# A change to a kernel

A Trainium2 kernel in raw Bass. Each change is traced through the code before it is run; then its result is given, and at the end why.

## The inputs

From the reference program:

~~~python
D_MODEL = 2048
BATCH = 1
SEQ = 256
DEPTH = 4
GRID_W = 64
CTX_LEN = 256
N_MIXERS = 3
EPS = 1e-6
F_GROUPS = 4
M_HEADS = 8
M_DQK = D_MODEL // (2 * M_HEADS)
M_DV = D_MODEL // M_HEADS
M_QK = M_HEADS * M_DQK
M_V = M_HEADS * M_DV
M_CHUNK = 64
M_IN = 2 * M_QK + 3 * M_V + 4 * M_HEADS
A_HEADS = 16
A_KV = 4
A_HD = 128
A_GROUP = A_HEADS // A_KV
A_Q = A_HEADS * A_HD
A_KVW = A_KV * A_HD
A_IN = 2 * A_Q + 2 * A_KVW
A_BLOCK = 128
A_ROT_AXIS = A_HD // 2
ROPE_THETA = 10000.0
N_FNET = (DEPTH + 2) // 3
N_MLSTM = (DEPTH + 1) // 3
N_ATTN = DEPTH // 3
DEPTH_2 = 1
N_HEADS = 16
HEAD_DIM = 64
N_KV = 4
HEADS_PER_KV = N_HEADS // N_KV
ATTN_WIDTH = N_HEADS * HEAD_DIM
KV_WIDTH = N_KV * HEAD_DIM
N_NSA_BRANCHES = 3
CMP_BLOCK = 32
CMP_STRIDE = 16
CMP_HIDDEN = 4 * HEAD_DIM
SEL_BLOCK = 64
N_SEL = 16
N_FORCED_LOCAL = 2
WINDOW = 512
Q_CHUNK = 32
FORCE_BONUS = 1e4
NEG_INF = -1e30
ROPE_THETA_2 = 500000.0
ROPE_DIM = HEAD_DIM // 4
HEAD_OUT_WIDTH = D_MODEL // N_HEADS
def setup_inputs(seed=0):
    out = dict(first_inputs(seed))
    for name, value in second_inputs(seed + 1).items():
        if name != "x":
            out[name + "_2"] = value
    return out
def setup_inputs(seed=0):
    import zlib
    import numpy as np
    out = dict(_drawn_inputs(seed))
    spreads = {}
    factors = {'norm_g': 3.314,
     'mlstm_hn': 8.0,
     'attn_qn': 8.0,
     'attn_kn': 8.0,
     'q_norm_g_2': 8.0,
     'k_norm_cmp_g_2': 8.0,
     'k_norm_slc_g_2': 8.0,
     'k_norm_swa_g_2': 8.0,
     'cmp_pos_emb_k_2': 8.0,
     'cmp_pos_emb_v_2': 6.128,
     'b_router_group_2': 8.0,
     'b_router_expert_2': 5.835}
    for name, (base, spread) in spreads.items():
        noise = np.random.default_rng([zlib.crc32(name.encode()), seed]).standard_normal(out[name].shape)
        drawn = base * np.exp(spread * noise) if base else spread * noise
        out[name] = __import__('jax').numpy.asarray(drawn.astype(out[name].dtype))
    for name, factor in factors.items():
        out[name] = (out[name] * factor).astype(out[name].dtype)
    return out
~~~

## The kernel

This version passes the check below. Parts that the changes do not touch are left out, as marked.

~~~python
import numpy as np
import concourse.bass as bass
from concourse import mybir
from contextlib import ExitStack
F32 = mybir.dt.float32
I32 = mybir.dt.int32
F32R = mybir.dt.float32r
BF16 = mybir.dt.bfloat16
ALU = mybir.AluOpType
ACT = mybir.ActivationFunctionType
AX = mybir.AxisListType.X
EPS = 1e-6
NB = 16
# ... lines 14 to 17 left out
NAR = 10272
R, NP = 5, 3
NS = 12
NADA = 256
NG0 = 4
GP = 8
GC = GP // 4
# ... lines 25 to 27 left out
class Ledger:
    def __init__(self):
        self.known, self.now = {}, {}
    def up(self, sig, *names):
        sig.n += sig.step
        for name in names:
            self.now.setdefault(name, []).append((sig.sem, sig.n))
        return sig.sem, sig.step
    def at(self, *names):
        return [t for name in names for t in self.known[name]] if self.known else []
# ... lines 38 to 40 left out
    def last(self, sig):
        return [(sig.sem, sig.n)]
class Once:
    def __init__(self, engine):
        self.engine, self.seen = engine, {}
    def wait_ge(self, *tokens):
        for group in tokens:
            for sem, value in group:
                if value > self.seen.get(id(sem), 0):
                    self.seen[id(sem)] = value
                    self.engine.wait_ge(sem, value)
# ... lines 52 to 59 left out
def _program(nc, I, out, stack):
    def sb(name, shape, dt=F32):
        return stack.enter_context(nc.sbuf_tensor(name, shape, dt))
    def sig(name, step=1):
        return Sig(stack.enter_context(nc.semaphore(name)), step)
    XD = nc.dram_tensor("xd", (NB, 128, 512), F32, kind="Internal").ap()
    XT = nc.dram_tensor("xtok", (256, 2048), F32, kind="Internal").ap()
    HH_ = sb("HTH", [128, NB, 512], F32R)
    HL_ = sb("HTL", [128, NB, 512], F32R)
    YT = sb("YT", [128, NB, 512])
    WR = sb("WR", [128, R, 1024])
    WH = sb("WH", [128, NP, 1024], F32R)
    WL = sb("WL", [128, NP, 1024], F32R)
    SCB = sb("SCB", [128, 2, 2048])
    JUNK = sb("JUNK", [128, 768])
    AR = sb("AR", [128, NAR])
    MOD = sb("MOD", [128, 4, 48, 2])
    ADAB = sb("ADAB", [128, 4, 48])
    NG = sb("NG", [128, 4, 16])
# ... lines 79 to 86 left out
    M_CS = sb("M_CS", [128, 552], F32R)
    RT = sb("RT", [128, 4])
    psum = [stack.enter_context(nc.psum_tensor(f"PS{i}", [128, 512], F32)) for i in range(8)]
    mm_done, hi_done, act_done = sig("mm_done"), sig("hi_done"), sig("act_done")
# ... lines 91 to 97 stand in the diff
    x_landed = [sig(f"x{i}_landed", 16) for i in range(4)]
    const_landed = {n: sig(f"const_{n}_landed", 16) for n in (
        "ident", "first", "gains", "c2", "ct0", "ct3", "mlstm", "attn", "masks", "pos", "nsa_c", "who", "w2", "kc",
        "vc", "ks", "kw", "r_w", "moe")}
    row_landed = [sig(f"row{t}_landed", 16) for t in range(5)]
    part_landed = [sig(f"part{b}_landed", 16) for b in range(4)]
    every = [mm_done, hi_done, act_done, lo_done, dve_done, ada_done, pool_done,
             x_stored, out_stored, *w_landed, *adap_landed, *adal_landed, *adaw_landed, *x_landed, *const_landed.values(), *row_landed, *part_landed]
    L = Ledger()
    place = {}
    plan = {"src": [], "split": [], "raw": {}, "slots": [], "slot": [], "before": {}, "held": {}, "first": {},
            "slot4": {}, "ada": [], "sp": [], "ring": None, "done": False, "ready": False}
    SQR = [AR[:, NAR - 512 * (i + 1):NAR - 512 * i] for i in range(2)]
    MOR = [AR[:, NAR - 1024 + 256 * i:NAR - 768 + 256 * i] for i in range(4)]
    RS = AR[:, NAR - 1536:NAR - 1024]
# ... lines 113 to 118 left out
        at = [0]
# ... lines 120 to 217 left out
    HF, LF = (x[:].rearrange("p b t -> p (b t)") for x in (HH_, HL_))
# ... lines 219 to 258 left out
        at = (0, 6144, 0, 2048)[s] + n * c
        return HF[:, at:at + n], LF[:, at:at + n]
    def hidden(s, x):
        n = 2 * slots_of(s)
        if (s, x) == (1, 0):
            hi, lo = M_CS[:, 0:256], M_CS[:, 256:512]
        else:
            at = (4096, 4096 - 256, 6144, 7168)[s] + n * x
            hi, lo = HF[:, at:at + n], LF[:, at:at + n]
# ... lines 268 to 284 left out
    def F_ORDER(tag):
# ... lines 286 to 290 left out
        gates = [(kind, n) for n in range(NB) for kind in ("gate", "mul")]
        return [*(("dft", g) for g in range(4)), ("mix", 0), *gates[0:8], ("mix", 1), *gates[8:16], ("mix", 2),
                *gates[16:24], *(("gate", n) for n in range(12, 16)), ("split", 12), ("mix", 3),
# ... lines 294 to 296 left out
    def f_ab(tag, g, tb):
        if tag == 0:
# ... lines 299 to 304 stand in the diff
    def ahead(job):
        s = plan[job][-1]
        if s < plan["first"]["moe"] <= s + NP:
            return plan["first"]["moe"]
        for n in range(s + 1, s + NP):
            if n < len(plan["split"]) and plan["split"][n] - plan["split"][n - 1] > 2:
# ... lines 311 to 313 left out
        return plan["slot"][p] if plan["slot"] else 0
    c2 = SML[:, 0:32]
# ... lines 316 to 322 stand in the diff
    LATER = {}
    for k, place_ in enumerate(SHARES[:20]):
        at = sum(map(len, LATER.values()))
        LATER[place_] = range(64 + at, 64 + at + (3 if k < 16 else 2))
    N1 = 64 // GP
    ENDS = [next(k for k, x in enumerate(SHARES) if GP * c + GP - 1 in LATER.get(x, ())) for c in range(N1, 2 * N1 - 1)]
    TURNS = {SHARES[k + 1]: N1 + i for i, k in enumerate(ENDS)}
    MODS = {SHARES[k + 2]: N1 + i for i, k in enumerate(ENDS)}
    def late_rows(c):
# ... lines 332 to 339 stand in the diff
        return 0 if s == DFT0 else 2 if s < 17 else (s + 2) % NP
    def part_of(W, s):
        if s in GATES0:
            return W[:, 2, 512 * (GATES0.index(s) % 2):512 * (GATES0.index(s) % 2) + 512]
        return W[:, ws(s), :]
# ... lines 345 to 351 left out
    def tensor_program(e):
        w = Once(e)
        held = {}
        turn = {"acc": 0, "wrk": 0}
        kept, resting = [], []
        def bank(b, job):
            if b in held:
                w.wait_ge(L.at(("free", held[b])))
            held[b] = job
            place[job] = psum[b]
            return psum[b]
        def acc(job, keep=False):
# ... lines 364 to 372 left out
        def weights(job, sources, raw=False):
# ... lines 374 to 387 left out
        def project(job, sources, n, rhs, ready, between=(), bank_of=acc):
# ... lines 389 to 391 left out
            for q, s in enumerate(numbers):
                wh = WH[:, ws(s), :].rearrange("p (k n) -> p k n", k=8)
                wl = WL[:, ws(s), :].rearrange("p (k n) -> p k n", k=8)
                w.wait_ge(L.at(("lo", s)))
# ... lines 396 to 402 left out
                i.then_inc(*L.up(mm_done, ("used", s), *([("full", job)] if c == K - 1 else [])))
# ... lines 404 to 406 left out
        def two_projects(jobs, sources, tag, cols):
            a, b = cols
            banks = [acc(job)[:, 0:b - a] for job in jobs]
            for q in range(2):
                for ps, job, source in zip(banks, jobs, sources):
                    s = weights(job, [source[q]])[q]
                    wh = WH[:, ws(s), :].rearrange("p (k n) -> p k n", k=8)
                    wl = WL[:, ws(s), :].rearrange("p (k n) -> p k n", k=8)
# ... lines 415 to 422 left out
        def hproject(job, src, tag, cols=ALL):
            a, b = cols
            project(job, halves(src), b - a, lambda c: (HH_[:, c, a:b], HL_[:, c, a:b]), ("h", tag))
        def high(tag, c, tb=None):
# ... lines 427 to 440 left out
        def kproject(tag, jobs, sources, cols, ready="h", between=()):
# ... lines 442 to 444 left out
            def columns(q, s, ms):
                wh = WH[:, ws(s), :].rearrange("p (k n) -> p k n", n=512)
                wl = WL[:, ws(s), :].rearrange("p (k n) -> p k n", n=512)
# ... lines 448 to 469 left out
            for q, s in enumerate(weights(("first", tag), [sources[n] for n in range(8)])):
                wh = WH[:, ws(s), :].rearrange("p (k n) -> p k n", n=512)
                wl = WL[:, ws(s), :].rearrange("p (k n) -> p k n", n=512)
# ... lines 473 to 491 left out
        def tproject(job, sources, tag, cols, bank_of=acc, between=()):
# ... lines 493 to 495 left out
            for q, piece in enumerate([p for src in sources for p in halves(src)]):
                s = weights(job, [piece])[q]
                wh = WH[:, ws(s), :].rearrange("p (k n) -> p k n", n=512)
                wl = WL[:, ws(s), :].rearrange("p (k n) -> p k n", n=512)
# ... lines 500 to 516 left out
        def keep_warm(ps, n):
            for _ in range(n):
                e.matmul(ps[:, 0:128], IDN[:], IDN[:], start=True, stop=True)
# ... lines 520 to 523 left out
        def sums_of(tag, n, bank_of, rows_of=None):
# ... lines 525 to 536 left out
            i.then_inc(*L.up(mm_done, ("full", ("stat", tag))))
# ... lines 538 to 540 left out
        def rows_from(tag, n, bank_of):
            ps = bank_of(("rs", tag))
            w.wait_ge(L.at(("rt", tag)))
            for tb in range(n // 128):
                i = e.matmul(ps[:, 128 * tb:128 * tb + 128], RT[:, tb:tb + 1].to_broadcast([128, 128]), IDN[:],
                             start=True, stop=True)
            i.then_inc(*L.up(mm_done, ("full", ("rs", tag))))
# ... lines 548 to 557 left out
        def outproject(src, tag, cols, sq=None, first=0):
# ... lines 559 to 586 left out
        def shares(c, pieces, bank_of):
            for m in pieces:
                half, kind, q = m // 8, m // 4 % 2, m % 4
                wa = share(GP * c + m).rearrange("p (k n) -> p k n", k=4)
                ps = place[("adr", c)] if m else bank_of(("adr", c))
                w.wait_ge(L.at(("adap", GP * c + m)))
                for k in range(4):
                    at = 32 * (4 * q + k) + (0 if kind else 2)
                    i = e.matmul(ps[32 * k:32 * k + 32, 256 * half:256 * half + 256], S2Q[:, at:at + 32], wa[:, k, :],
                                 start=m == 0, stop=m == GP - 1)
                i.then_inc(*L.up(mm_done, ("adap_used", GP * c + m), *([("full", ("adr", c))] if m == GP - 1 else [])))
        def turn_share(c, bank_of):
            ps = bank_of(("adt", c))
            w.wait_ge(L.at(("adrow", c), "first"))
# ... lines 601 to 606 stand in the diff
            t = slice(128 * tb, 128 * tb + 128)
            for k in ks:
                c, o = 4 * g + k, ps[:, 256 * (k // 2):256 * (k // 2) + 256]
                w.wait_ge(L.at(("h", tag, c)))
                e.matmul(o, HH_[:, c, t], wh[:, k, :], start=k % 2 == 0, stop=False)
                e.matmul(o, HH_[:, c, t], wl[:, k, :], start=False, stop=False)
                i = e.matmul(o, HL_[:, c, t], wh[:, k, :], start=False, stop=k % 2 == 1)
# ... lines 614 to 620 stand in the diff
            left = []
            def some_shares(n):
                for _ in range(n):
                    c, m = left.pop(0)
                    shares(c, [m], side(c))
            def burst(n):
                return lambda: some_shares(n)
            def chunk(c, then={}):
                s = GATES0[c]
                wh, wl = part_of(WH, s), part_of(WL, s)
                w.wait_ge(L.at(("lo", s), ("h", 0, c)))
                for k, ps in enumerate(gates):
                    b = slice(128 * k, 128 * k + 128)
                    e.matmul(ps[:], wh[:, b], HH_[:, c, :], start=c == 0, stop=False)
                    e.matmul(ps[:], wh[:, b], HL_[:, c, :], start=False, stop=False)
                    i = e.matmul(ps[:], wl[:, b], HH_[:, c, :], start=False, stop=c == 15)
                    names = ([("full", ("gate", 0, k))] if c == 15 else []) + (
                        [("used", s)] if k == NG0 - 1 else [])
                    if names:
# ... lines 640 to 672 stand in the diff
                some_shares(4)
                transform(g, 1)
                turn_share(u + 1, side(u + 1))
                transform(g, 2)
                some_shares(4)
# ... lines 678 to 680 left out
                chunk(2 * u + 3)
            chunk(14)
            transform(3, 0)
            transform(3, 1)
            chunk(15)
# ... lines 686 to 701 stand in the diff
            def dft(g):
                banks = [(acc if g < 2 else wrk)(("dft", tag, g, tb)) for tb in tbs]
                s = weights(("dft", tag), [I["dft_d"]] if g == 0 else [])[0]
                if g == 0:
                    wh, wl = (W[:, ws(s), :].rearrange("p (k n) -> p k n", n=256) for W in (WH, WL))
                    w.wait_ge(L.at(("lo", s)))
                    first_piece(tag, 0, [ps[:, 0:256] for ps in banks], lambda part, k, m, x: (x, (wh, wl)[part][:, k, :]),
                                lambda H, c, m: H[:, c, 128 * tbs[m]:128 * tbs[m] + 128], lambda c, m: high(tag, c, tbs[m]), 1)
                for tb, ps in zip(tbs, banks):
                    i = halved(ps, s, tag, g, tb, range(0 if g else 2, 4))
                    i.then_inc(*L.up(mm_done, ("full", ("dft", tag, g, tb)),
# ... lines 713 to 880 left out
                def at():
                    turn_keys(g)
                    turn_keys(g + 1)
# ... lines 884 to 1075 left out
        def moe():
# ... lines 1077 to 1131 left out
            def gate_up(s, x, between):
                banks = [acc(("gu", s, x, i)) for i in range(len(TILES[s]))]
                for q in range(8):
                    n = weights(("gu", s, x), [lambda r, q=q: I["e_gu"][bass.DynSlice(r[s] * 32 + (8 * x + q), 1)]])[q]
                    wh = WH[:, ws(n), :].rearrange("p (k n) -> p k n", n=512)
                    wl = WL[:, ws(n), :].rearrange("p (k n) -> p k n", n=512)
                    w.wait_ge(L.at(("lo", n)))
                    for i, ps in enumerate(banks):
                        t = slice(128 * i, 128 * i + 128)
                        for k in range(2):
                            c = 2 * q + k
                            hi, lo = rows_at(s, c)
# ... lines 1144 to 1150 left out
            def down(s, between):
                banks = {}
                for q, (b, x) in enumerate(down_order(s)):
                    n = weights(("dn", s),
                                [lambda r, b=b, x=x: I["e_d"][bass.DynSlice(r[s] * 16 + (4 * b + x), 1)]])[q]
                    wh = WH[:, ws(n), :].rearrange("p (k n) -> p k n", n=512)
                    wl = WL[:, ws(n), :].rearrange("p (k n) -> p k n", n=512)
                    if x == 0:
                        banks[b] = [acc(("dn", s, b, i)) for i in range(len(TILES[s]))]
                    hi, lo = hidden(s, x)
                    w.wait_ge(L.at(("lo", n)), L.at(("hs", s, x)))
# ... lines 1162 to 1168 left out
                    m.then_inc(*L.up(mm_done, ("used", n), *([("full", ("dn", s, b))] if x == 3 else [])))
# ... lines 1170 to 1179 left out
            i.then_inc(*L.up(mm_done, ("full", ("stat", "nsa"))))
# ... lines 1181 to 1212 left out
        moe()
        plan["done"] = True
# ... lines 1215 to 1222 stand in the diff
                    return
                loaded[0] += 1
                if before:
                    w.wait_ge(L.at(before))
                s = plan["slot"][p]
                e.dma_start(WR[:, s, 0:width(p)], plan["src"][p]).then_inc(*L.up(w_landed[s], ("w", p)))
        def cut_to(n):
            while cut[0] < min(n, len(plan["split"])):
                s = cut[0]
                cut[0] += 1
                p = plan["split"][s]
                w.wait_ge(L.at(("w", p)))
                w.wait_ge(L.at(*(("used", n_) for n_ in users_before(s))))
                e.activation(part_of(WH, s), place_of(plan["slot"][p])[:, 0:width(s)], ACT.Copy, scale=1.0).then_inc(
                    *L.up(hi_done, ("hi", s)))
                if s:
                    load_pieces(plan["split"][s - 1])
# ... lines 1240 to 1244 left out
        def root(tag, n):
            ps = place[("stat", tag)]
            w.wait_ge(L.at(("full", ("stat", tag))))
            if tag in (0, 1, 2):
                w.wait_ge(L.at(("table", tag)))
            e.activation(RT[:, 0:n // 128], ps[:, 0:n // 128], ACT.Sqrt, bias=EPSC[:], scale=1.0 / 2048).then_inc(
                *L.up(act_done, ("root", tag), *([] if tag == 3 else [("free", ("stat", tag))])))
            if tag == 3:
                e.activation(RT[:, 2:4], ps[:, 2:4], ACT.Sqrt, bias=EPSS[:], scale=1.0 / 2048).then_inc(
                    *L.up(act_done, ("root", tag), ("free", ("stat", tag))))
        def modnorm(tag, before, cols, free):
            root(before, cols[1] - cols[0])
            cut_to(plan["first"][tag] + NP - 1)
            for j in range(NB):
# ... lines 1259 to 1261 left out
                for i, ((a, b), v) in enumerate(segments(cols)):
                    m = len(segments(cols)) * j + i
                    mo = MOR[m % 4][:, 0:b - a]
                    sh = MOD[:, tag, j, v:v + 1]
                    w.wait_ge(L.at(("mo", tag, m), mod(tag, 0, j)), L.at(*free))
                    e.activation(HH_[:, j, a:b], mo, ACT.Identity, bias=sh, scale=1.0).then_inc(
                        *L.up(act_done, ("hh", tag, m)))
                    if on_pool(cols, j, v):
                        w.wait_ge(L.last(act_done))
                        e.activation(mo, mo, ACT.Identity, bias=sh, scale=1.0).then_inc(
                            *L.up(act_done, ("mo2", tag, m)))
        def load_shares(place_):
            for n in LATER.get(place_, ()):
# ... lines 1275 to 1302 stand in the diff
            for n in range(NG0):
                gate(("gate", 0, n), 512, F_TMP[n % 2], [("gated", 0, n - 2)] if n >= 2 else [])
# ... lines 1305 to 1307 left out
        def square(tag, n, cols, src_cols=None):
# ... lines 1309 to 1312 left out
            if tag == 3:
                w.wait_ge(L.at("ge"))
                e.activation(SQR[n % 2][:, 256:512], YT[:, n, 256:512], ACT.Square, scale=GE[:, n:n + 1]).then_inc(
                    *L.up(act_done, ("sq", tag, n)))
            if n == NB - 1 and tag in (0, 1):
                e.activation(SQR[n % 2][:, 0:256], YT[:, n, a:a + 256], ACT.Square, scale=1.0).then_inc(
                    *L.up(act_done, ("sqh", tag)))
                w.wait_ge(L.at(("x", tag, n)))
                e.activation(SQR[n % 2][:, 256:512], YT[:, n, a + 256:b], ACT.Square, scale=1.0).then_inc(
                    *L.up(act_done, ("sq", tag, n)))
                return
            e.activation(SQR[n % 2][:, 0:b - a], YT[:, n, a:b], ACT.Square, scale=1.0).then_inc(
                *L.up(act_done, ("sq", tag, n)))
        def split_y(tag, n, cols, free):
            a, b = cols
            w.wait_ge(L.at(("y", tag, n)), L.at(*free))
            e.activation(HH_[:, n, a:b], YT[:, n, a:b], ACT.Copy, scale=1.0).then_inc(
                *L.up(act_done, ("yh", tag, n)))
        def outproject(tag, sq, free):
            w.wait_ge(L.at(*free))
            lag = 1
            for n in range(NB + lag):
# ... lines 1335 to 1344 left out
                if tag == "nsa" and n == 14:
                    e.activation(E_RT, EPSC[:].to_broadcast([128, 2]), ACT.Sqrt, scale=1.0).then_inc(*L.up(act_done))
                if tag in (0, 1, 2) and n == 14:
                    e.activation(RT[:, 0:1], EPSC[:], ACT.Sqrt, scale=1.0).then_inc(*L.up(act_done, ("table", tag)))
                if tag == "nsa" and n == NB:
                    w.wait_ge(L.at(("full", ("stat", "nsa"))), L.last(act_done))
                    e.activation(E_RT, place[("stat", "nsa")][:, 0:2], ACT.Sqrt, bias=EPSC[:], scale=1.0 / 2048).then_inc(
# ... lines 1352 to 1354 left out
        def rows_out(j):
            w.wait_ge(L.at(("full", ("tx", j)), ("full", ("po", 15))))
            e.activation(TX[:, :, 128 * j:128 * j + 128], place[("tx", j)][:, 0:256].rearrange("p (t n) -> p t n", t=2),
                         ACT.Copy, scale=1.0).then_inc(*L.up(act_done, ("rowx", j), ("free", ("tx", j))))
        def gate(job, n, tmp, free):
            ps = place[job]
            w.wait_ge(L.at(("full", job)), L.at(*free))
# ... lines 1362 to 1373 stand in the diff
            w.wait_ge(L.at(("full", ("dft", tag, g, tb))))
            e.activation(s[:, 0:1], ps[:, 0:1], ACT.Copy, scale=1.0).then_inc(*L.up(act_done, ("ab", tag, g)))
            e.activation(d, ps[:, 256:512], ACT.Copy, scale=1.0).then_inc(
# ... lines 1377 to 1381 left out
        def spread_in(v, q):
            w.wait_ge(L.at(("full", ("sc", v, q))))
            e.activation(SCB[:, v, 512 * q:512 * q + 512], place[("sc", v, q)][:], ACT.Copy, scale=1.0).then_inc(
# ... lines 1385 to 1390 stand in the diff
            tbs = list(range(a0 // 128, b0 // 128))
            if tag == 0:
# ... lines 1393 to 1395 left out
            for kind, n in F_ORDER(tag):
# ... lines 1397 to 1399 left out
                elif kind == "mix":
                    for i in range(2):
# ... lines 1402 to 1406 left out
                        e.activation(F_Q[i][:, 0:ns, 1:128], ps[:, 0:256 * ns].rearrange("p (s t) -> p s t", s=ns)[:, :, 129:256],
                                     ACT.Copy, scale=MSK[:] if i == 0 else 1.0).then_inc(
# ... lines 1409 to 1427 left out
        def mlstm():
# ... lines 1429 to 1443 left out
            def q_(h):
# ... lines 1445 to 1449 left out
                e.activation(M_QK[h % 2][:, 0, :], place[("q", h)][:], ACT.Copy, scale=ASC).then_inc(
# ... lines 1451 to 1513 left out
        def attn():
# ... lines 1515 to 1577 left out
            def turned(h):
# ... lines 1579 to 1788 left out
        def moe():
# ... lines 1790 to 1815 left out
            def split(s, x):
# ... lines 1817 to 1847 left out
    def vector_program(e):
# ... lines 1849 to 1854 left out
        def tt(o, a, b, op, *names):
            e.tensor_tensor(o, a, b, op).then_inc(*done(*names))
# ... lines 1857 to 1860 left out
        def stt(o, a, s, b, op0, op1, *names):
            e.scalar_tensor_tensor(out=o, in0=a, scalar=s, in1=b, op0=op0, op1=op1).then_inc(*done(*names))
        def copy(o, a, *names):
            e.tensor_copy(o, a).then_inc(*done(*names))
# ... lines 1865 to 1869 left out
        def cut_to(n):
            while cut[0] < min(n, len(plan["split"])):
                s = cut[0]
                cut[0] += 1
                order("cut", s)
                w.wait_ge(L.at(("hi", s)))
                e.tensor_tensor(part_of(WL, s), place_of(plan["slot"][plan["split"][s]])[:, 0:width(s)],
                                part_of(WH, s).bitcast(F32), ALU.subtract).then_inc(
                    *L.up(lo_done, ("lo", s), ("wfree", plan["split"][s])))
# ... lines 1879 to 1900 left out
        def ada_finish(l, part, b0, b1):
# ... lines 1902 to 1905 left out
            for v in both(l, p.start):
                m = MOD[:, l, p, v]
                w.wait_ge(L.last(ada_done))
                e.tensor_tensor(m, m, ADAB[:, l, p], ALU.add).then_inc(*L.up(ada_done, name))
# ... lines 1910 to 1913 left out
        def bg(n):
            for _ in range(n):
                if todo:
                    l, part, b, half = todo.pop(0)
# ... lines 1918 to 1922 left out
        def settle(l, part, b=15):
# ... lines 1924 to 1928 left out
        def rstd(before, n):
            w.wait_ge(L.at(("root", before)))
            recip(RT[:, 0:n // 128], RT[:, 0:n // 128], ("rt", before))
            return place[("rs", before)]
        def mod_of(c):
            l, g = divmod(c, N1)
            turned = place[("adt", c)][:, 0:GP].rearrange("p (b j) -> p b j", j=4)
            bias = lambda b: ADAB[:, l, b].rearrange("p (b a) -> p b a", a=1).to_broadcast([128, GC, 2])
            p, q = slice(GC * g, GC * g + GC), slice(16 + GC * g, 16 + GC * g + GC)
            w.wait_ge(L.at(("full", ("adt", c))))
            tt(MOD[:, l, q, :], turned[:, :, 2:4], bias(q), ALU.add)
            tt(MOD[:, l, p, :], turned[:, :, 0:2], bias(p), ALU.add, ("mod", l, 0, g), ("free", ("adt", c)))
            w.wait_ge(L.last(dve_done))
# ... lines 1942 to 1947 stand in the diff
            w.wait_ge(L.at(("odds", tag, g, tb)))
# ... lines 1949 to 1957 stand in the diff
                stt(HL_[:, j, a:b], MOR[m % 4], MOD[:, 0, j, v:v + 1], HHF[:, j, a:b], ALU.add, ALU.subtract,
                    ("h", 0, j), ("hm", 0, m))
# ... lines 1960 to 1980 stand in the diff
                    transformed(0, u // 2 - 1, 1)
                cut_to(GATES0[2 * u + 1] + 1 if u else 4)
                if u % 2 == 0 and u:
                    transformed(0, u // 2 - 1, 2)
# ... lines 1985 to 1991 stand in the diff
            for tb in range(2, 4):
                transformed(0, 3, tb)
            cut_to(17 + NP)
        def modnorm(tag, before, cols):
            settle(tag, 1 if tag < 3 else 2)
            rs = rstd(before, cols[1] - cols[0])
            segs = segments(cols)
            late = []
            w.wait_ge(L.at(("full", ("rs", before))))
            def low(m, j, a, b, v):
                if on_pool(cols, j, v):
                    return
                w.wait_ge(L.at(("hh", tag, m)))
                stt(HL_[:, j, a:b], MOR[m % 4][:, 0:b - a], MOD[:, tag, j, v:v + 1], HHF[:, j, a:b], ALU.add,
                    ALU.subtract, ("h", tag, j), ("hm", tag, m))
            for j in range(NB):
# ... lines 2008 to 2010 left out
                w.wait_ge(L.at(mod(tag, 1, j)))
# ... lines 2012 to 2024 left out
        def gate(job, dst, tmp, *names):
# ... lines 2026 to 2038 left out
        def outproject(tag, cols):
# ... lines 2040 to 2042 left out
            for n in range(NB):
# ... lines 2044 to 2066 left out
                for (a, b), v in segments(cols):
                    if tag == "nsa":
                        g = 0.5
                    else:
                        w.wait_ge(L.at(("mod", tag, 2, n // 8) if tag == 0 else ("mod", tag, 2)))
# ... lines 2072 to 2091 left out
        w.wait_ge(L.at("tc2", "c2"))
        stt(SML[:, 32:64], SML[:, 32:64], 1.0, c2, ALU.add, ALU.mult)
        w.wait_ge(L.last(dve_done), L.at("const"))
# ... lines 2095 to 2104 stand in the diff
            if tag == 0:
                first_norm()
            else:
# ... lines 2108 to 2311 left out
        def attn():
# ... lines 2313 to 2384 left out
            def turned(h):
# ... lines 2386 to 2467 left out
            def low(j):
                if j % 2 == 0:
                    w.wait_ge(L.at(("hh", tag, j)))
                    hi, lo = dst(j)
                    tt(lo, MOR[j % 4], hi, ALU.subtract, ("h", tag, j), ("hm", tag, j))
# ... lines 2473 to 2791 left out
        def moe():
# ... lines 2793 to 2912 left out
            def rows_in(s, p):
                n = slots_of(s)
                w.wait_ge(L.at(("xh", s, 2 * p), ("xh", s, 2 * p + 1)))
                for i in range(2):
                    c = 2 * p + i
                    hi, lo = rows_at(s, c)
# ... lines 2919 to 2929 left out
            def split(s, x):
                n = slots_of(s)
                ps = place[("ht", s, x)][:, 0:2 * n].rearrange("p (b t) -> p b t", b=2)
                hi, lo = hidden(s, x)
# ... lines 2934 to 2944 left out
            late = {0: [late_0], 1: [late_1], 2: [indices, addresses], 3: [late_2], 4: [late_3], 5: [late_4], 6: [late_5]}
            left = []
# ... lines 2947 to 2978 left out
    def gpsimd_program(e):
# ... lines 2980 to 3030 left out
        def gainnorm(tag, dst):
            for j in range(1, NB, 2):
                w.wait_ge(L.at(("hh", tag, j)))
                hi, lo = dst(j)
                e.tensor_tensor(lo, MOR[j % 4], hi, ALU.subtract).then_inc(*done(("h", tag, j), ("hm", tag, j)))
        def nsa():
# ... lines 3037 to 3054 left out
            def spread(i):
                w.wait_ge(L.at(("kr", 2 + i), ("mv", i)))
                for par in range(2):
                    for half in range(2):
                        e.dma_start(N_KD[i][64 * half:64 * half + 64, par::2, :],
                                    N_KR[i][64 * par:64 * par + 64, :, :]).then_inc(
                            *L.up(const_landed[("ks", "kw")[i]], ("kd", i)))
# ... lines 3062 to 3119 left out
    def sync_program(e):
        w = Once(e)
        at = [plan["split"][plan["first"][3]], 0]
# ... lines 3123 to 3125 left out
        def load_pieces(limit=len(plan["src"])):
            while at[0] < limit:
                p = at[0]
                before = plan["before"][p]
                if before and before not in passed or p >= moe_first and not group:
                    return
                at[0] += 1
                if before:
                    w.wait_ge(L.at(before))
                s = plan["slot"][p]
                source = plan["src"][p]
                if p >= moe_first:
                    source = source(group).rearrange("a p n -> (a p) n") if plan["ready"] else None
                e.dma_start(place_of(s), source).then_inc(*L.up(w_landed[s], ("w", p)))
        def load_ada(limit):
# ... lines 3141 to 3155 stand in the diff
        for n in range(64):
            load_share(n)
        load_ada(2)
        old = {0: None, 1: 0, 3: 2, "nsa": "fin"}
        for kind, *x in plan["sp"]:
# ... lines 3161 to 3183 left out
            elif kind == "reload":
# ... lines 3185 to 3191 left out
                e.dma_start(YT[:, n, a:b], source[n, :, a:b]).then_inc(*L.up(x_landed[n % 4], ("xr", tag, n)))
            else:
                tag, n, (a, b) = x
                w.wait_ge(L.at(("x", tag, n)))
                e.dma_start(XD[n, :, a:b], YT[:, n, a:b]).then_inc(*L.up(x_stored, ("xst", tag)))
        w.wait_ge(L.at(("xst", "fin")), L.at("out"))
# ... lines 3198 to 3204 stand in the diff
            order += [("merge", 2 * n, 0), ("merge", 2 * n + 1, 0), ("pool", n)]
        for n in range(NB):
# ... lines 3207 to 3211 left out
        for tag, job in first_of.items():
# ... lines 3213 to 3252 left out
def _rows(w, kk=4):
    k, m = w.shape
    return np.ascontiguousarray(w.reshape(k // 128 // kk, kk, 128, m).transpose(0, 2, 1, 3)).reshape(
        k // 128 // kk, 128, kk * m)
# ... lines 3257 to 3265 left out
def _constants():
# ... lines 3267 to 3307 left out
    low = np.where(np.arange(128)[None] <= p, 0.0, -1e30)
    full = np.zeros((128, 128))
# ... lines 3310 to 3317 left out
def layout(x, c, ctx, c_ctx, ada_w, ada_b, norm_g, fnet_w_gate, fnet_w_out, mlstm_w_in,
# ... lines 3319 to 3324 left out
    A = _constants()
# ... lines 3326 to 3329 left out
    ada_w, ada_b = ada_w[..., p3], ada_b[..., p3]
# ... lines 3331 to 3333 left out
        a[..., p, :] for a in (fnet_w_gate, mlstm_w_in, attn_w_in, w_in_2, w_router_group_2, w_router_expert_2,
                               w_expert_gate_2, w_expert_up_2))
# ... lines 3336 to 3343 stand in the diff
    o = _fourier_order()
    A["f_gate0"] = con(fnet_w_gate[0][:, o][:, 0:128 * NG0].reshape(16, 128, 128 * NG0))
# ... lines 3346 to 3356 left out
    for at, src in ((0, 0), (64, 8), (32, 16), (96, 24)):
# ... lines 3358 to 3369 left out
    turned = lambda g_: g_.reshape(64, 2)[:, ::-1].reshape(128)
# ... lines 3371 to 3376 left out
    at = [0]
# ... lines 3378 to 3429 left out
~~~

## The check

Each version is built for the chip and then run in the instruction-level simulator with its race detector on. The run must end, and the outputs must be finite and agree with the reference within bounds. A version can fail by a data race, a semaphore race, a deadlock, NaN or inf, wrong values, a read of memory that it has not written, or a refusal by the build. The simulator fills memory that was never written with NaN and refuses most reads of bytes that still belong to an earlier tile. The race detector takes semaphore waits and drains, with what follows from them, as order. Queue order serves between TensorE's matmuls and transposes, except in the row-tile case below; on another engine it does not order a compute instruction's write after an earlier compute instruction's read, whatever the distance. It also counts as data races, when nothing orders them, two engines on one PSUM bank and 32-partition quadrant, reads included; two matmuls from different row tiles of one tiling mode into one bank and quadrant; and two Pool instructions in which different Q7 cores both read or both write the same 16 partitions, the cores being counted from each operand's start partition. A wait on an engine's compute instruction covers its earlier compute instructions. Most reads of SBUF or PSUM bytes last written under another tensor's name are refused, padding included.

## Change 1, to the kernel above

~~~diff
--- before.py
+++ after.py
@@ -91,7 +91,7 @@
     lo_done = sig("lo_done")
     dve_done, ada_done, pool_done = sig("dve_done"), sig("ada_done"), sig("pool_done")
     w_landed = [sig(f"w{i}_landed", 16) for i in range(NS)]
-    adap_landed = [sig(f"adap{i}_landed", 16) for i in range(6)]
+    adap_landed = [sig(f"adap{i}_landed", 16) for i in range(8)]
     adal_landed = [sig(f"adal{i}_landed", 16) for i in range(3)]
     adaw_landed = [sig(f"adaw{i}_landed", 16) for i in range(2)]
     x_stored, out_stored = sig("x_stored", 16), sig("out_stored", 16)
@@ -299,6 +299,8 @@
             return YT[:, 4 * g + tb, 0:256], YT[:, 4 * g + tb, 256:512]
         return YT[:, 4 * g + 2 * tb - 4, 0:256], YT[:, 4 * g + 2 * tb - 3, 0:256]
     def mod(tag, part, j):
+        if tag == 0 and part < 2 and j < GC:
+            return ("mod", 0, part, "first", j)
         return ("mod", tag, part, j // GC) if tag in (0, 1) and part < 2 else ("mod", tag, part)
     def halves(src):
         return [src[:, 0:1024], src[:, 1024:2048]]
@@ -316,7 +318,7 @@
     S2Q = AR[:, 8204:8718]
     S2 = S2Q[:, 2:514].rearrange("p (k n) -> p k n", n=32)[:, :, 0:2]
     SEL = SML[:, 64:68]
-    ADAP = [AR[:, 1024 * i:1024 * i + 1024] for i in range(6)]
+    ADAP = [*(AR[:, 1024 * i:1024 * i + 1024] for i in range(6)), WR[:, 3, :], WR[:, 4, :]]
     ADAW = [WR[:, 3, :], WR[:, 4, :]]
     ADAL = [AR[:, 4620:5644], AR[:, 5644:6668], AR[:, 7180:8204]]
     SHARES = [("gate", n) for n in range(NG0, NB)] + [("out", n) for n in range(2, NB)]
@@ -332,8 +334,10 @@
         return c >= N1 and SHARES[ENDS[c - N1] + 1][0] == "out"
     def rows_of(c):
         return (AR[:, 7180:7692] if c < N1 else AR[:, 0:512] if late_rows(c) else SQR[0])[:, 0:32 * GP]
+    def turn_of(n):
+        return (n + 2) % 8
     def share(n):
-        return ADAP[n % 6] if n < 64 else ADAL[(n - 64) % 3]
+        return ADAP[turn_of(n)] if n < 64 else ADAL[(n - 64) % 3]
     GATES0 = [0, 1, 2, *range(4, 17)]
     DFT0 = 3
     def ws(s):
@@ -601,6 +605,21 @@
             for b in range(GC):
                 i = e.matmul(ps[:, 4 * b:4 * b + 4], rows_of(c)[:, 128 * b:128 * b + 128], SEL, start=True, stop=True)
             i.then_inc(*L.up(mm_done, ("full", ("adt", c))))
+        def first_share(m, bank_of):
+            b, kind, q = m // 4, m // 2 % 2, m % 2
+            wa = share(m).rearrange("p (k n) -> p k n", k=8)
+            ps = place[("adr", 0, b)] if m % 4 else bank_of(("adr", 0, b))
+            w.wait_ge(L.at(("adap", m)))
+            for k in range(8):
+                at = 32 * (8 * q + k) + (0 if kind else 2)
+                i = e.matmul(ps[32 * (k % 4):32 * (k % 4) + 32, 0:128], S2Q[:, at:at + 32], wa[:, k, :],
+                             start=m % 4 == 0 and k < 4, stop=m % 4 == 3 and k >= 4)
+            i.then_inc(*L.up(mm_done, ("adap_used", m), *([("full", ("adr", 0, b))] if m % 4 == 3 else [])))
+        def first_turn(b):
+            ps = bank(6 + b, ("adt", 0, b))
+            w.wait_ge(L.at(("adrow", 0, b), "first"))
+            e.matmul(ps[:, 0:4], rows_of(0)[:, 128 * b:128 * b + 128], SEL, start=True, stop=True).then_inc(
+                *L.up(mm_done, ("full", ("adt", 0, b))))
         def halved(ps, s, tag, g, tb, ks):
             wh, wl = (part_of(W, s).rearrange("p (k n) -> p k n", n=256) for W in (WH, WL))
             w.wait_ge(L.at(("lo", s)))
@@ -614,7 +633,7 @@
             return i
         def first_gates():
             def side(c):
-                return lambda job: bank(6 + c % 2, job)
+                return lambda job: place[job] if held.get(6 + c % 2) == job else bank(6 + c % 2, job)
             weights(("first", 0), [I["f_gate0"][c] for c in range(3)])
             weights(("dft", 0), [I["dft_d"]])
             weights(("first", 0), [I["f_gate0"][c] for c in range(3, NB)])
@@ -640,33 +659,51 @@
                         i.then_inc(*L.up(mm_done, *names))
                     if k in then:
                         then[k]()
+            def first_chunk():
+                s = GATES0[0]
+                wh, wl = part_of(WH, s), part_of(WL, s)
+                w.wait_ge(L.at(("lo", s), ("hh", 0, 0), ("hh", 0, 1)))
+                for part in (wh, wl):
+                    for k, ps in enumerate(gates):
+                        e.matmul(ps[:], part[:, 128 * k:128 * k + 128], HH_[:, 0, :], start=part is wh, stop=False)
+                for m in (6, 7):
+                    first_share(m, side(1))
+                w.wait_ge(L.at(("h", 0, 0)))
+                for k, ps in enumerate(gates):
+                    i = e.matmul(ps[:], wh[:, 128 * k:128 * k + 128], HL_[:, 0, :], start=False, stop=False)
+                i.then_inc(*L.up(mm_done, ("used", s)))
             def transform(g, tb):
-                ps = place[("dft", 0, 0, 0)] if g == tb == 0 else bank(4 + tb % 2, ("dft", 0, g, tb))
+                ps = bank(4 + tb % 2, ("dft", 0, g, tb))
                 i = halved(ps, DFT0, 0, g, tb, range(4))
                 i.then_inc(*L.up(mm_done, ("full", ("dft", 0, g, tb)), *([("used", DFT0)] if (g, tb) == (3, 3) else [])))
-            first, stat = side(0)(("adr", 0)), side(1)(("stat", "x0"))
+            first, stat = side(0)(("adr", 0, 0)), side(1)(("stat", "x0"))
             keep_warm(first, 22)
-            for m in range(4):
-                shares(0, [m], lambda job: first)
+            for m in range(2):
+                first_share(m, lambda job: first)
                 keep_warm(stat, 3)
             sums_of("x0", 512, lambda job: stat)
+            for m in range(2, 4):
+                first_share(m, lambda job: first)
+            first_turn(0)
+            rows_from("x0", 512, lambda job: bank(5, job))
+            for m in range(4, 6):
+                first_share(m, side(1))
+            gates = [bank(n, ("gate", 0, n)) for n in range(NG0)]
+            first_chunk()
+            first_turn(1)
+            left += [(1, m) for m in range(8)]
+            some_shares(2)
+            chunk(1, {1: burst(2)})
+            some_shares(2)
             for k in (6, 7):
-                spread(k)
-            shares(0, range(4, 6), side(0))
-            rows_from("x0", 512, lambda job: bank(5, job))
-            shares(0, range(6, 8), side(0))
-            turn_share(0, side(0))
-            gates = [bank(n, ("gate", 0, n)) for n in range(NG0)]
-            left += [(1, m) for m in range(8)]
-            keep_warm(gates[0], 13)
-            chunk(0, {1: burst(2), 3: burst(2)})
-            chunk(1, {1: burst(2), 3: burst(2)})
+                spread(k, 4 + k % 2)
+            some_shares(2)
             turn_share(1, side(1))
             for g in range(3):
                 u = 2 * g + 1
                 left += [(u + 1, m) for m in range(8)] + [(u + 2, m) for m in range(8)]
                 if g == 0:
-                    keep_warm(bank(4, ("dft", 0, 0, 0)), 13)
+                    keep_warm(side(0)(("adr", 2)), 13)
                 chunk(2 * u, {3: burst(4)})
                 chunk(2 * u + 1)
                 transform(g, 0)
@@ -686,16 +723,16 @@
             transform(3, 2)
             transform(3, 3)
             turn["acc"], turn["wrk"] = 3, 3
-        def spread(k):
+        def spread(k, b):
             v, q = divmod(k, 4)
-            ps = bank(k % 6, ("sc", v, q))
+            ps = bank(b, ("sc", v, q))
             for k in range(4):
                 i = e.matmul(ps[:, 128 * k:128 * k + 128], S2[:, 4 * q + k, v:v + 1].to_broadcast([128, 128]),
                              IDN[:], start=True, stop=True)
             i.then_inc(*L.up(mm_done, ("full", ("sc", v, q))))
         w.wait_ge(L.at("ident"), L.at("s2"), L.at("const"))
         for k in range(6):
-            spread(k)
+            spread(k, k)
         def fnet(tag, jj, cols):
             a0, b0 = cols
             tbs = list(range(a0 // 128, b0 // 128))
@@ -1215,8 +1252,8 @@
     def scalar_program(e):
         w = Once(e)
         cut, loaded = [0], [0]
-        def load_pieces(freed):
-            while loaded[0] < plan["split"][plan["first"][3]]:
+        def load_pieces(freed, limit=len(plan["src"])):
+            while loaded[0] < min(limit, plan["split"][plan["first"][3]]):
                 p = loaded[0]
                 before = plan["before"][p]
                 if before and before[1] > freed:
@@ -1275,28 +1312,34 @@
                 w.wait_ge(L.at(("adap_used", n - 3)) if n >= 67 else L.at(("adap_used", 63), ("full", ("adt", N1 - 1))))
                 e.dma_start(share(n), I["ada_p"][n]).then_inc(*L.up(adal_landed[(n - 64) % 3], ("adap", n)))
         def first_norm():
-            root("x0", 512)
+            cut_to(1)
             spread_in(0, 1)
             spread_in(0, 3)
             spread_in(1, 1)
-            cut_to(2)
+            root("x0", 512)
+            first_row(0)
             w.wait_ge(L.at(("full", ("rs", "x0"))))
             e.activation(RS, place[("rs", "x0")][:], ACT.Copy, scale=1.0).then_inc(
                 *L.up(act_done, "rs_x0", ("free", ("rs", "x0"))))
-            spread_in(1, 3)
             for u in range(8):
                 if u % 2 == 0 and u:
                     odds(0, u // 2 - 1, 0)
-                adap_row(u)
+                if u:
+                    adap_row(u)
                 if u > 1:
                     odds(0, (u - 2) // 2, 3 if u % 2 else 1)
                 for j in (2 * u, 2 * u + 1):
+                    if j == 1:
+                        first_row(1)
+                        cut_to(2)
                     for i, ((a, b), v) in enumerate(segments(ALL)):
                         w.wait_ge(L.at(("mo", 0, 2 * j + i), mod(0, 0, j)))
                         e.activation(HH_[:, j, a:b], MOR[(2 * j + i) % 4], ACT.Identity, bias=MOD[:, 0, j, v:v + 1],
                                      scale=1.0).then_inc(*L.up(act_done, ("hh", 0, 2 * j + i)))
                 if u % 2 == 0 and u:
                     odds(0, u // 2 - 1, 2)
+                if u == 1:
+                    spread_in(1, 3)
                 cut_to(18 if u == 7 else GATES0[2 * u + 2] + 1 if u else 4)
             for tb in range(2):
                 odds(0, 3, tb)
@@ -1362,12 +1405,15 @@
             e.activation(tmp[:, 0:n], ps[:, 0:n], ACT.Tanh, scale=0.5).then_inc(*L.up(act_done, ("tanh", job)))
         def adap_row(c):
             w.wait_ge(L.at(("full", ("adr", c))))
-            if c:
-                w.wait_ge(L.at(("full", ("adt", c - 1))))
+            w.wait_ge(L.at(("full", ("adt", c - 1)) if c > 1 else ("full", ("adt", 0, 1))))
             if late_rows(c):
                 w.wait_ge(L.at(("y", 0, 15)))
             e.activation(rows_of(c), place[("adr", c)][:, 0:32 * GP], ACT.Copy, scale=1.0).then_inc(
                 *L.up(act_done, ("adrow", c), ("free", ("adr", c))))
+        def first_row(b):
+            w.wait_ge(L.at(("full", ("adr", 0, b))))
+            e.activation(rows_of(0)[:, 128 * b:128 * b + 128], place[("adr", 0, b)][:, 0:128], ACT.Copy, scale=1.0).then_inc(
+                *L.up(act_done, ("adrow", 0, b), ("free", ("adr", 0, b))))
         def odds(tag, g, tb):
             s, d = f_ab(tag, g, tb)
             ps = place[("dft", tag, g, tb)]
@@ -1385,6 +1431,8 @@
                 *L.up(act_done, ("scb", v, q), ("free", ("sc", v, q))))
         for n in range(NB):
             square("x0", n, ALL)
+            if n == 6:
+                load_pieces(-1, 1)
         load_pieces(-1)
         def fnet(tag, before, jj, cols, free):
             a0, b0 = cols
@@ -1942,6 +1990,15 @@
             stt(MOD[:, l, q, :], MOD[:, l, q, :], 1.0,
                 NG[:, l, p].rearrange("p (b a) -> p b a", a=1).to_broadcast([128, GC, 2]), ALU.add, ALU.mult,
                 ("mod", l, 1, g))
+        def first_mod(b):
+            turned, q = place[("adt", 0, b)], 16 + b
+            w.wait_ge(L.at(("full", ("adt", 0, b))))
+            tt(MOD[:, 0, q, :], turned[:, 2:4], ADAB[:, 0, q:q + 1].to_broadcast([128, 2]), ALU.add)
+            tt(MOD[:, 0, b, :], turned[:, 0:2], ADAB[:, 0, b:b + 1].to_broadcast([128, 2]), ALU.add,
+               ("mod", 0, 0, "first", b), ("free", ("adt", 0, b)))
+            w.wait_ge(L.last(dve_done))
+            stt(MOD[:, 0, q, :], MOD[:, 0, q, :], 1.0, NG[:, 0, b:b + 1].to_broadcast([128, 2]), ALU.add, ALU.mult,
+                ("mod", 0, 1, "first", b))
         def transformed(tag, g, tb):
             s, d = f_ab(tag, g, tb)
             even = place[("dft", tag, g, tb)][:, 1:256]
@@ -1949,9 +2006,8 @@
             tt(s[:, 1:256], even, d[:, 1:256], ALU.add, ("ab", tag, g))
             tt(d[:, 1:256], even, d[:, 1:256], ALU.subtract, ("ab", tag, g), ("free", ("dft", tag, g, tb)))
         def first_norm():
-            rstd("x0", 512)
-            cut_to(2)
-            w.wait_ge(L.at("rs_x0"))
+            cut_to(1)
+            rs = rstd("x0", 512)
             late = []
             def low(m, j, a, b, v):
                 w.wait_ge(L.at(("hh", 0, m)))
@@ -1960,21 +2016,30 @@
             for u in range(8):
                 if u % 2 == 0 and u:
                     transformed(0, u // 2 - 1, 0)
-                mod_of(u)
+                if u:
+                    mod_of(u)
                 for j in (2 * u, 2 * u + 1):
-                    w.wait_ge(L.at(mod(0, 1, j), ("x", "x0", j)))
+                    if u == 0:
+                        first_mod(j)
+                    w.wait_ge(L.at(mod(0, 1, j), ("x", "x0", j), "rs_x0" if j else ("full", ("rs", "x0"))))
                     for i, ((a, b), v) in enumerate(segments(ALL)):
                         m = 2 * j + i
                         if m >= 4:
                             w.wait_ge(L.at(("hm", 0, m - 4)))
-                        stt(MOR[m % 4], YT[:, j, a:b], MOD[:, 0, 16 + j, v:v + 1], RS[:, a:b], ALU.mult, ALU.mult,
-                            ("mo", 0, m))
+                        stt(MOR[m % 4], YT[:, j, a:b], MOD[:, 0, 16 + j, v:v + 1], (RS if j else rs)[:, a:b], ALU.mult,
+                            ALU.mult, ("mo", 0, m), *([] if j else [("free", ("rs", "x0"))]))
                         late.append((m, j, a, b, v))
                         if len(late) > 2:
                             low(*late.pop(0))
-                for x in late:
-                    low(*x)
-                late.clear()
+                    if j == 1:
+                        cut_to(2)
+                    if u == 0 or j % 2:
+                        for x in late:
+                            low(*x)
+                        late.clear()
+                if u == 1:
+                    w.wait_ge(L.at(("full", ("sc", 1, 2))))
+                    copy(SCB[:, 1, 1024:1536], place[("sc", 1, 2)][:], ("scb", 1, 2), ("free", ("sc", 1, 2)))
                 if u % 2 and u > 1:
                     transformed(0, (u - 3) // 2, 3)
                 elif u % 2 == 0 and u:
@@ -1985,7 +2050,7 @@
                 cut_to(18 if u == 7 else GATES0[2 * u + 2] + 1)
             for tb in range(2):
                 transformed(0, 3, tb)
-            w.wait_ge(L.at(*(("scb", v, q) for v in range(2) for q in (1, 3))))
+            w.wait_ge(L.at(*(("scb", v, q) for v in range(2) for q in (1, 3))), L.last(dve_done))
             for n in range(NG0):
                 w.wait_ge(L.last(dve_done))
                 gate(("gate", 0, n), f_z(0, n), F_TMP[n % 2], ("gated", 0, n))
@@ -2095,10 +2160,9 @@
         scaled(S2, SML[:, 32:64].rearrange("p (k v) -> p k v", v=2), 0.5, ALU.mult, "s2")
         for n in range(NB - 1):
             square_sum("x0", n)
-        for v in range(2):
-            for q in (0, 2):
-                w.wait_ge(L.at(("full", ("sc", v, q))))
-                copy(SCB[:, v, 512 * q:512 * q + 512], place[("sc", v, q)][:], ("scb", v, q), ("free", ("sc", v, q)))
+        for v, q in ((0, 0), (0, 2), (1, 0)):
+            w.wait_ge(L.at(("full", ("sc", v, q))))
+            copy(SCB[:, v, 512 * q:512 * q + 512], place[("sc", v, q)][:], ("scb", v, q), ("free", ("sc", v, q)))
         w.wait_ge(L.last(dve_done), L.at("const", "first"))
         def fnet(tag, before, jj, cols):
             a0, b0 = cols
@@ -3141,15 +3205,14 @@
             while at[1] < min(limit, len(plan["ada"])):
                 a = at[1]
                 at[1] += 1
-                if plan_ada_before(a) is not None:
-                    w.wait_ge(L.at(("ada_used", plan_ada_before(a))))
+                w.wait_ge(L.at(("adap_used", 60 + a) if a < 2 else ("ada_used", plan_ada_before(a))))
                 s = plan_ada_slot(a)
                 e.dma_start(ADAW[s], plan["ada"][a]).then_inc(*L.up(adaw_landed[s], ("adaw", a)))
         e.dma_start(c2, I["c2"]).then_inc(*L.up(const_landed["c2"], "c2"))
         def load_share(n):
-            if n >= 6:
-                w.wait_ge(L.at(("adap_used", n - 6)))
-            e.dma_start(share(n), I["ada_p"][n]).then_inc(*L.up(adap_landed[n % 6], ("adap", n)))
+            if n >= 8:
+                w.wait_ge(L.at(("adap_used", n - 8)))
+            e.dma_start(share(n), I["ada_p"][n]).then_inc(*L.up(adap_landed[turn_of(n)], ("adap", n)))
         for n in range(NB):
             e.dma_start(YT[:, n, :], I["xt"][n]).then_inc(
                 *L.up(x_landed[n // 4], *(("x", "x0", k) for k in range(n // 4 * 4, n // 4 * 4 + 4))))
@@ -3198,7 +3261,7 @@
     def plan_ada_slot(a):
         return a % 2
     def plan_ada_before(a):
-        return None if a < 2 else a - 2
+        return a - 2
     def N_FILL():
         order = []
         for n in range(8):
@@ -3336,8 +3399,10 @@
     xt = np.concatenate([ctx[0], x[0]], 0)
     A["xt"] = con(xt.T.reshape(16, 128, 512))
     A["ada_w"] = con(ada_w.transpose(0, 2, 1).reshape(4, 48, 128, 2048))
-    A["ada_p"] = np.concatenate([_rows(ada_w[l][:, n + 512 * g + 256 * h:n + 512 * g + 256 * h + 256])
-                                 for l in range(2) for g in range(4) for h in range(2) for n in (0, 2048)])
+    A["ada_p"] = np.concatenate(
+        [_rows(ada_w[0][:, n + 128 * b:n + 128 * b + 128], 8) for b in range(2) for n in (0, 2048)] +
+        [_rows(ada_w[l][:, n + 256 * g:n + 256 * g + 256]) for l in range(2) for g in range(8) if l or g
+         for n in (0, 2048)])
     A["c2"] = con(np.stack([c[0], c_ctx]).reshape(2, 16, 128).transpose(2, 1, 0).reshape(128, 32))
     A["ada_b"] = _col(ada_b)
     A["norm_g"] = _col(norm_g)
~~~

### Trace

1. Hunks in order.
- `adap_landed` grows from 6 to 8 semaphores.
- `mod(0, part<2, j<2)` gets the names `("mod",0,part,"first",j)`.
- `ADAP` gains `WR[:,3,:]` and `WR[:,4,:]`, the bytes of `ADAW`. `turn_of(n)=(n+2)%8` picks the slot.
- New `first_share` (jobs `("adr",0,b)`) and `first_turn` (banks 6+b).
- `side` reuses a held bank. New `first_chunk`. `transform(0,0)` takes bank 4 itself. The tensor prologue is reordered, and `spread(6)`, `spread(7)` move to banks 4 and 5.
- Scalar: `load_pieces(-1,1)` at n=6, `first_norm` reordered, new `first_row`, `spread_in(1,3)` moved to u=1.
- Vector: new `first_mod`, j=0 reads PSUM `rs` directly, the copy of `("sc",1,2)` moves to u=1.
- Sync: `load_ada` waits `("adap_used",60+a)`, `load_share` waits n-8.
- Host layout of `ada_p`.

2. Share ring. Shares 0..7 take slots 2,3,4,5,6,7,0,1. Share n≥8 waits `("adap_used", n-8)`, the last user of the same slot and semaphore, so one DMA is in flight per semaphore. `first_share` posts `adap_used` for 0..7 and `shares` for 8..63. Is `ADAW` overwritten too early? Slot 6 (`WR[:,3]`) has n%8=4, last n=60. Slot 7 (`WR[:,4]`) has last n=61. `plan_ada_slot(a)=a%2`, and the waits are 60 and 61, which match. Whether `plan["slot"]` ever yields 3 or 4 is in left-out lines.

3. Layout. `_rows(.,8)` of 2048×128 gives (2,128,1024), and b×n gives 4 sources, so 8 pieces with index 4b+2·kind+q. This equals `m//4, m//2%2, m%2`. The rest is 15 groups × 2 × 4 = 120 pieces, 128 in all, as before. The order h,n,q per 256 columns is unchanged for c≥1. `at` peaks at 32·15+2=482, and 482+32=514 is the width of `S2Q`. In bounds.

4. Accumulation in `first_share`. Quadrant k%4 receives k and k+4. `start` is set for m%4==0 and k<4, once per quadrant. The Trainium skill, PSUM — Partial Sum Buffer, states that a first matmul clears the bits only for its bank and the quadrants it writes, so k=1..3 do not disturb quadrant 0. Between m=1 and m=2 the other matmuls (`keep_warm(stat,3)`, `sums_of`) go to bank 7. For b=1 (bank 7), `first_chunk` writes banks 0..3 between m=5 and m=6. Each quadrant sums 4 chunks per kind, as in `shares`.

5. Bank 6: `("adr",0,0)`, then `first_turn(0)` waits free from `first_row(0)`. Scalar order is `cut_to(1)`, three `spread_in`, `root`, `first_row(0)`. `root` needs the full stat, which tensor issues before m=2,3. No cycle. `rows_from` takes bank 5, held by `("sc",1,1)`, freed by `spread_in(1,1)`, and waits `rt` from vector `rstd`. Vector `cut_to(1)` needs `("hi",0)`, from scalar `cut_to(1)`, which needs piece 0, loaded at n=6.

6. Bank 7: stat, then `first_share(4)` waits its free from `root`. `first_turn(1)` waits `first_row(1)`, reached by scalar at j=1 after hh 0,1. `("adr",1)` then waits `("free",("adt",0,1))` from `first_mod(1)`. `adap_row(1)` writes `rows_of(1)`, the bytes of `rows_of(0)`, after `("full",("adt",0,1))`, which follows `first_turn(0)` on `mm_done`. Closed by that wait.

7. Deadlock in `first_chunk`? It waits hh 0,1, which need `mo` 0,1, which need `first_mod(0)` and full `rs`, all issued earlier on tensor. Then `("h",0,0)`: at u=0 vector flushes `late` after j=0, so `low` 0 and 1 run before `first_mod(1)` blocks. `chunk(1)` needs `("lo",1)` and `("h",0,1)`: scalar `cut_to(2)` runs at j=1 after `first_row(1)`, vector `cut_to(2)` after `mo` 2,3, then the flush. All producers come first. The `start` flags fall on the four wh·HH matmuls, one per gate bank, and the three products match `chunk`.

8. Deferred spreads. Bank 4 was held by `("sc",1,0)`, freed in the vector prologue. `spread(7)` takes bank 5 and waits all free tokens of `("rs","x0")`: scalar's copy and vector's two `stt`. Shares of c=1 number 2+2+2+2=8. `transform(0,0)` waits the vector copy at the end of u=1, which needs `mod_of(1)` and hh 4..7, among others. `transform(0,1)` waits `spread_in(1,3)` at scalar u=1. At g=0, `keep_warm(side(0)(("adr",2)))` waits `first_mod(0)`, and the later `bank_of` reuses the held bank. Readers of `SCB` in `load_ada` consumers are left out.

9. The new PSUM read. `place[("rs","x0")]` is bank 5, and `rstd` returns it as `rs`. Two engines read it.
- Scalar: `w.wait_ge(L.at(("full", ("rs", "x0"))))` then `e.activation(RS, place[("rs", "x0")][:], ACT.Copy ...)`, all 128 partitions, 512 columns.
- Vector, j=0: `w.wait_ge(L.at(mod(0, 1, j), ("x", "x0", j), "rs_x0" if j else ("full", ("rs", "x0"))))` then `stt(..., (RS if j else rs)[:, a:b], ...)`, all 128 partitions.
The operand is legal, one PSUM tensor input. Is the vector read ordered with the scalar read? At j=0 the wait on `"rs_x0"` is dropped.

10. Search for a transitive order, scalar before vector. Before the j=0 `stt`, vector has waited `("hi",0)`, `root`, `("full",("adt",0,0))`, its own `dve_done`, and full `rs`. `first_turn(0)` waited `("adrow",0,0)`, an `act_done` value from `first_row(0)`, which precedes the RS copy. Full `rs` also precedes the copy. No token reaches the copy's increment.

11. The other direction. Before the copy, scalar's newest wait is full `rs`, which covers vector's `recip` through `rt`, and that precedes the `stt`. Scalar waits `("mo",0,0)` only after the copy, at hh 0. That orders hh after the `stt`, not the copy against it. The loops of both `first_norm` functions are printed in the diff at these places, and no other wait stands there. The Trainium skill, PSUM — Partial Sum Buffer, states that a ScalarE read and a VectorE read of one bank and quadrant collide, and the check counts this as a data race. Both reads are released by the same `mm_done` value, so they are unordered on every schedule.

12. Remaining places. The scalar read of bank 6 in `first_row(0)` precedes `first_turn(0)` by the free wait, and vector reads it after full. `MOR` reuse at m≥4 waits `hm`. In `first_mod` the `stt` follows `L.last(dve_done)`. Tanh replaces Sqrt tables under compiler loads. No new SBUF is allocated, and two semaphores are small growth.

13. Weighing. The build should accept the operands, and no wait cycle was found up to the point of step 9. The unordered ScalarE and VectorE reads of bank 5 are certain and come early, in the first norm, before any doubt about `WR` slots or `SCB` readers. The forecast is a data race, a PSUM bank conflict on `("rs","x0")`.

Verdict before the run: it fails with a data race (chance of passing: 10 in 100).

### Result

The version failed with a data race.

~~~text
PsumBankConflict: PSUM bank conflict (core 0): Activation READ(PS5) and the earlier DVE READ(PS5) both use PSUM bank 5, partitions 0-31, and nothing orders them: the earlier instruction is DVE instruction #27 and engine Activation is only synchronized with DVE instructions through #22.
Prior Instruction I-18008 : DVE TensorScalarPtr out=[dt.float32@AR_set+9504:[[10272, 128], [1, 256]]] in=[dt.float32@YT_set+256:[[8192, 128], [1, 256]], dt.float32@MOD_set+32:[[384, 128], [1, 1]], dt.float32@PS5_set+256:[[512, 128], [1, 256]]] op0=AluOpType.mult reverse0=False op1=AluOpType.mult reverse1=False apply_transpose=False is_tensor_scalar_addr=False is_scalar_tensor_tensor=True is_tensor_tensor_scan=False negate_second_output=False  update:S[dve_done]++1
Current Instruction I-24863 : ACT Activation wait:S[mm_done]>=13 out=[dt.float32@AR_set+8736:[[10272, 128], [1, 512]]] in=[dt.float32@PS5_set:[[512, 128], [1, 512]], 0, 1, 0] func=ActivationFunctionType.Copy  update:S[act_done]++1
~~~

## Trying a fix

Steps 9 to 11 found it: the `RS` copy is I-24863, waiting only `mm_done` 13, and DVE #27, I-18008, is the j=0 `stt` on columns 256 to 511; ACT knows DVE through #22. Waiting for both `mo` tokens orders the copy after that read and keeps the direct read.

~~~diff
--- before.py
+++ after.py
@@ -1319,5 +1319,5 @@
             root("x0", 512)
             first_row(0)
-            w.wait_ge(L.at(("full", ("rs", "x0"))))
+            w.wait_ge(L.at(("full", ("rs", "x0")), ("mo", 0, 0), ("mo", 0, 1)))
             e.activation(RS, place[("rs", "x0")][:], ACT.Copy, scale=1.0).then_inc(
                 *L.up(act_done, "rs_x0", ("free", ("rs", "x0"))))
~~~

Both j=0 `stt` reads of PS5 now precede the copy. No cycle: they need `first_row(0)`, already issued, and never `"rs_x0"`; `low` waits for `hh` only after both reads, and j=1 waits for the copy. The remaining risk is a second fault that the first hid, in the moved spreads, the shared `WR` slots or the left-out readers of `SCB`. Chance of passing: 77 in 100.

The patched version passed the check.

The run confirms that the added wait closes the bank conflict and brings no deadlock or further race in the simulator; the patched version was not run on a chip. The patch cures the fault and keeps the direct j=0 read. It gives up the overlap of scalar's `RS` copy with `first_mod(0)` and the two reads, and `("hh",0,0)` now also follows `("mo",0,1)`. The printed lines show no second place to mend.

## Why change 1 failed

Two engines must not be in one PSUM bank and quadrant at once, reads against reads included; the rule stands in the check and in the Trainium skill, PSUM — Partial Sum Buffer. Before the change vector waited `"rs_x0"` and read `RS` in SBUF, so ScalarE alone read the bank. On a chip (not run) both reads of the failing version wait for the same `mm_done` token, and vector's read also for its modulation values, so nothing keeps the two from overlapping. The page reports that colliding readers raise an error and mostly return wrong data.

The trace in hindsight. Steps 9 to 11 decided it: they named bank 5, the dropped `"rs_x0"` wait at j=0, and searched both directions for an order. Steps 2 and 8 rested on left-out lines: whether `plan["slot"]` yields 3 or 4, and who reads `SCB`. The patched version keeps those lines unchanged and passed, so both doubts, and the wait-cycle questions of steps 5 to 8, are settled for the simulator. Step 12's remark on table loads was not traced to any printed line.

To carry over. When a change lets one engine read a PSUM bank directly instead of waiting for another engine's SBUF copy of it, list every access by another engine to the same bank and 32-partition quadrants, and check that a semaphore wait, or what follows from waits, orders it with the new read. A shared wait on the matmul's completion orders neither read against the other.
